# A change to a kernel

A Trainium2 kernel in raw Bass. Each change is traced through the code before it is run; then its result is given, and at the end why.

## The inputs

From the reference program:

~~~python
D_MODEL = 1024
BATCH = 1
SEQ = 256
DEPTH = 2
N_MIXERS = 2
HEAD_DIM = 64
N_HEADS = D_MODEL // HEAD_DIM
ATTN_WIDTH = N_HEADS * HEAD_DIM
ROPE_THETA = 10000.0
NORM_EPS = 1e-6
NSA_KV_HEADS = 2
NSA_GROUP = N_HEADS // NSA_KV_HEADS
NSA_KV_WIDTH = NSA_KV_HEADS * HEAD_DIM
NSA_BRANCHES = 3
CMP_LEN = 32
CMP_STRIDE = 16
CMP_HIDDEN = 256
SLC_LEN = 64
SLC_TOP = 16
WIN_LEN = 512
NSA_IN = ATTN_WIDTH + 6 * NSA_KV_WIDTH + ATTN_WIDTH + NSA_BRANCHES * N_HEADS
SLC_Q_BLOCK = 32
WIN_Q_BLOCK = 128
DIL_PATTERNS = ((128, 1), (512, 4), (2048, 16))
DIL_GROUP_HEADS = (N_HEADS - 2 * (N_HEADS // 3), N_HEADS // 3, N_HEADS // 3)
DIL_IN = 4 * ATTN_WIDTH
DIL_Q_BLOCK = 32
DEPTH_2 = 1
CONV_A_WIDTH = 512
CONV_A_K = 3
DN_HEADS = 8
DN_DK = 128
DN_DV = 128
DN_CONV_K = 5
CHUNK = 64
DN_QK = DN_HEADS * DN_DK
DN_VW = DN_HEADS * DN_DV
N_BRANCH = 2
D_FF = 2816
N_MOD = 9
EPS = 1e-6
IN_COLS = sum(SPLIT_SIZES)
SPLIT_OFFSETS = tuple(int(v) for v in np.cumsum(SPLIT_SIZES)[:-1])
def setup_inputs(seed=0):
    out = dict(first_inputs(seed))
    for name, value in second_inputs(seed + 1).items():
        if name != "x":
            out[name + "_2"] = value
    return out
def setup_inputs(seed=0):
    import zlib
    import numpy as np
    out = dict(_drawn_inputs(seed))
    spreads = {}
    factors = {'norm_g': 3.882,
     'ada_b': 3.415,
     'nsa_pe_k': 8.0,
     'nsa_pe_v': 7.076,
     'nsa_ck_w1': 3.04,
     'nsa_ck_w2': 2.987,
     'norm_ffn1_2': 5.51,
     'norm_mix_2': 2.919,
     'a_log_fwd_2': 2.958,
     'dn_norm_2': 63.535,
     'norm_ffn2_2': 21.918,
     'norm_final_2': 8.697}
    for name, (base, spread) in spreads.items():
        noise = np.random.default_rng([zlib.crc32(name.encode()), seed]).standard_normal(out[name].shape)
        drawn = base * np.exp(spread * noise) if base else spread * noise
        out[name] = jnp.asarray(drawn.astype(out[name].dtype))
    for name, factor in factors.items():
        out[name] = (out[name] * factor).astype(out[name].dtype)
    return out
~~~

## The kernel

This version passes the check below. Parts that the changes do not touch are left out, as marked.

~~~python
from contextlib import ExitStack
import numpy as np
import concourse.bass as bass
from concourse import mybir
P = 128
T = 256
TT = T // P
D = 1024
KC = D // P
NH, DH = 16, 64
G, HG = 2, 8
SCALE = DH ** -0.5
# ... lines 13 to 19 left out
EPS = 1e-6
# ... lines 21 to 39 left out
HALF = P // 2
def constants():
# ... lines 42 to 49 left out
    add("ident", np.eye(P))
    add("ones", np.ones((P, P)))
# ... lines 52 to 70 left out
    row, col = p[:, None] % HALF, np.arange(HALF)[None, :]
    add("ident_half", row == col)
    for lv in range(N_LEVELS):
        s = 1 << lv
        add(f"level_{lv}", (row // (2 * s) == col // (2 * s)) & (row // s != col // s))
# ... lines 76 to 220 left out
    w = A["w_in_2"][0]
    for j in range(6):
        s.append(gemm("qkv", j, w, 3 * CONV_A + 512 * j, 512, act))
    both = {0: ("dve", "act"), 1: ("dve", "act")}
    s.append(gemm("ba", 0, w, BA_AT, GATE_W, both))
    for j in range(3):
        s.append(gemm("ca", j, w, CONV_A * j, CONV_A, (act, act, dve)[j]))
    for j in range(2):
        s += [gemm("z", j, w, Z_AT + 512 * j, 512, act), ada(24 + j)]
    for j in range(4):
        s += [gemm("gate", j, w, BA_AT + GATE_W * (j + 1), GATE_W, act), ada(26 + j)]
    for j in range(2):
        s.append(gemm("a_out", j, A["w_a_out_2"][0], 512 * j, 512, dve, CONV_A // P))
    for j in range(2):
        s.append(gemm("b_out", j, A["w_b_out_2"][0], 512 * j, 512, dve))
    for j in range(2):
        s.append(gemm("mix_out", j, A["w_out_2"][0], 512 * j, 512, gated))
    ffn("ffn2", A["w_ffn2_up_2"][0], A["w_ffn2_down_2"][0], {})
    return s
def second_turns():
    t = turns("norm2", 4, "dve") + turns("ffn1_h", FFN_OUTS, "dve") + turns("norm3", 4, "dve")
    t += turns("qkv", 12) + turns("prod", 2) + turns("cab", 2, "dve") + turns("v", 4) + turns("grow", 1, "act")
    t += turns("y_b", 4, "dve") + turns("merged", 4, "dve")
    return t + turns("norm4", 4, "dve") + turns("ffn2_h", FFN_OUTS, "dve")
def turns(name, n, reader=None):
    return [(name, b, reader or ("act", "dve")[b % 2]) for b in range(n)]
def left_order(last_block):
    names = [("norm0", 4), ("nsa_o", 4), ("norm1", 4), ("dil_o", 4)]
    if last_block == 2:
        names += [("norm2", 4), ("ffn1_h", FFN_OUTS), ("norm3", 4), ("y_a", 2), ("y_b", 4), ("merged", 4),
                  ("norm4", 4), ("ffn2_h", FFN_OUTS)]
    return [(n, b) for n, k in names for b in range(k)]
class Chain:
    def __init__(self, eng, sem):
        self.eng, self.sem, self.n = eng, sem, 0
    def __call__(self, ins):
        self.mark(ins)
        self.wait()
    def mark(self, ins):
        self.n += 1
        ins.then_inc(self.sem, 1)
    def wait(self):
        self.eng.wait_ge(self.sem, self.n)
def build(nc, A, const_ap, out, last_block=2):
    ctx = ExitStack()
    with ctx:
        def sb(name, shape, dtype=F32):
            return ctx.enter_context(nc.sbuf_tensor(name, shape, dtype))
        def sem(name):
            return ctx.enter_context(nc.semaphore(name))
        const = sb("const", [P, CONST_TABLE.shape[1]])
        def C(name):
            a, b = CONST_AT[name]
            return const[:, a:b]
        ident, ones = C("ident"), C("ones")
        ring = sb("ring", [P, RING, UNIT])
        x = sb("x", [P, TT, D])
        xn = sb("xn", [P, TT, D])
        lhs_hi = sb("lhs_hi", [P, KC, T], F32R)
        lhs_lo = sb("lhs_lo", [P, KC, T], F32R)
        rows = sb("rows", [P, 3, P])
        cols = sb("cols", [P, 3, P])
        c_act = sb("c_act", [P, 2 * KC])
        ada_acc = sb("ada_acc", [P, SUMS, 512])
        mod_shift = sb("mod_shift", [P, 5, KC])
        mod_tmp = sb("mod_tmp", [P, 4])
        mod_scale = sb("mod_scale", [P, 5, KC])
        gate_row = sb("gate_row", [P, 2, D])
        y_gated = xn[:, 0, :].rearrange("p (t n) -> p t n", t=2)
# ... lines 290 to 295 stand in the diff
        w_parts = sb("w_parts", [P, 2 * SPLIT * UNIT], F32R)
        w_hi = w_parts[:, 0:SPLIT * UNIT].rearrange("p (s n) -> p s n", s=SPLIT)
        w_lo = w_parts[:, SPLIT * UNIT:].rearrange("p (s n) -> p s n", s=SPLIT)
        lane_mem = nc.alloc_sbuf_tensor_at("lane_mem", [P, 2 * SPLIT * UNIT], F32, offset=parts_at)
        up_hi = nc.alloc_sbuf_tensor_at("up_hi", [P, FC, T], F32R, offset=arena_at + 4 * UP_AT)
        up_lo = nc.alloc_sbuf_tensor_at("up_lo", [P, FC, T], F32R, offset=arena_at + 4 * (UP_AT + FC * T))
        bank = [ctx.enter_context(nc.psum_tensor(f"bank{i}", [P, 512], F32))[:, :] for i in range(8)]
        class Space:
            def __init__(self, at=0, memory=None, end=ARENA):
                self.at, self.memory, self.end = at, arena if memory is None else memory, end
            def take(self, *shape):
                n = 1
                for s in shape:
                    n *= s
                assert self.at + n <= self.end, (self.at, n)
                view = self.memory[:, self.at:self.at + n]
                self.at += n
                names = "abcd"[:len(shape)]
                if len(shape) > 1:
                    view = view.rearrange(f"p ({' '.join(names)}) -> p {' '.join(names)}",
                                          **dict(zip(names, shape)))
                return view
        landed = [sem(f"landed{i}") for i in range(RING)]
        pe_units = sem("pe_units")
        hi_ready = sem("hi_ready")
        lo_ready = {e: sem("lo_ready_" + e) for e in ("dve", "pool")}
        hi_used = sem("hi_used")
        parts_used = sem("parts_used")
        left_hi, left_lo = sem("left_hi"), sem("left_lo")
        ada_units = sem("ada_units")
        gemm_tile0 = sem("gemm_tile0")
        y_ready = [sem(f"y_ready{t}") for t in range(TT)]
        bank_free = {(e, t): sem(f"bank_free_{e}{t}") for e in ("dve", "act") for t in range(TT)}
        bank_free.update({("gated", t): y_ready[t] for t in range(TT)})
        turned = sem("turned")
        turn_read = {"dve": sem("turn_read_dve"), "act": sem("turn_read_act")}
        params_in = sem("params_in")
        x_in = sem("x_in")
        const_in = sem("const_in")
        cols_done = sem("cols_done")
        cols_ready = sem("cols_ready")
        c_ready = sem("c_ready")
        ada_summed = sem("ada_summed")
        mod_ready = sem("mod_ready")
        dve_chain = sem("dve_chain")
        act_chain = sem("act_chain")
        x_half, x_full = sem("x_half"), sem("x_full")
        x_scaled = sem("x_scaled")
        gained_half, gained_full = sem("gained_half"), sem("gained_full")
        half_squared, squared = sem("half_squared"), sem("squared")
        gained_mean, gained_rstd = sem("gained_mean"), sem("gained_rstd")
        scale_ready, shifted_left = sem("scale_ready"), sem("shifted_left")
        out_done = {e: sem("out_done_" + e) for e in ("dve", "act")}
        gain_in = sem("gain_in")
        squares = sem("squares")
        mean_ready = sem("mean_ready")
        rstd_ready = sem("rstd_ready")
        xn_ready = {"dve": sem("xn_ready_dve"), "act": sem("xn_ready_act")}
        stored = sem("stored")
        stages, ada_stage, gemm_stage = first_stages(A)
        if last_block == 2:
            stages += second_stages(A, ada_stage, gemm_stage)
        plan = Plan(stages)
        TURNS = turn_order(last_block)
        TURN_AT = {(n, b): i for i, (n, b, _) in enumerate(TURNS)}
        LEFT_AT = {key: i for i, key in enumerate(left_order(last_block))}
        def turn_bank(name, b=0):
            return bank[4 + TURN_AT[name, b] % 2]
        def turn_reader(name, b=0):
# ... lines 365 to 486 left out
        def turn(pe, name, b, blocks):
# ... lines 488 to 490 left out
            for src, kin, mout, col in blocks:
                mm = pe.transpose(bank[4 + i % 2][0:mout, col:col + kin], src, ident[0:kin, 0:kin])
# ... lines 493 to 546 left out
        def ada_sum(pe, n):
# ... lines 548 to 553 left out
            if n % 6 < 4:
                for c in range(4):
                    mm = pe.matmul(sums[:, c:c + 1], acc[:, c * P:(c + 1) * P], ones[:, 0:1],
                                   start=True, stop=True)
            else:
                for c in range(4):
                    r = 4 * n + c
                    mm = pe.matmul(bank[6][:, c * P:(c + 1) * P], ones, acc[:, c * P:(c + 1) * P],
# ... lines 562 to 578 left out
        def bias_pick(r):
            return ident[0:120, r:r + 1].broadcast_to([120, P])
# ... lines 581 to 614 left out
        def norm0_dve(dve, link):
# ... lines 616 to 619 left out
            dve.tensor_scalar(stat[:, 0, 1, :], stat[:, 0, 0, :], 1.0 / D, EPS, ALU.mult, ALU.add).then_inc(mean_ready, 1)
# ... lines 621 to 653 left out
        def stat_at(layer, field, tt, gained=False):
# ... lines 655 to 693 left out
        def square(act, layer, tt, half, gained=False):
# ... lines 695 to 717 left out
        def mean_dve(dve, layer, tt):
            dve.wait_ge(squared, 2 * layer + tt + 1)
            b = stat_at(layer, 1, tt)
            dve.tensor_scalar(b, b, stat_at(layer, 0, tt), EPS, ALU.add, ALU.add).then_inc(mean_ready, 1)
# ... lines 722 to 730 left out
        def row_scale_dve(dve, layer, tt, link):
# ... lines 732 to 734 left out
            if layer == 1:
                a, b, r2 = [stat_at(layer, f, tt, True) for f in range(3)]
                link(dve.tensor_scalar(b, b, a, r, ALU.add, ALU.mult))
                dve.tensor_scalar(b, b, r, EPS, ALU.mult, ALU.add).then_inc(gained_mean, 1)
                dve.wait_ge(gained_rstd, tt + 1)
                ins = dve.tensor_scalar(row_scale[:, tt, :], ident, r, r2, ALU.mult, ALU.mult)
            else:
                ins = dve.tensor_scalar(row_scale[:, tt, :], ident, r, None, ALU.mult)
# ... lines 743 to 873 left out
        class Attention:
# ... lines 875 to 920 left out
            def turn_probs(self, pe, j):
# ... lines 922 to 924 left out
                for b in range(3):
                    mm = pe.transpose(bank[2 + j % 2][:, b * P:(b + 1) * P],
                                      self.probs[:, j % 2, b * P:(b + 1) * P], ident)
# ... lines 928 to 1442 left out
        gained = dil_q.rearrange("p t h d -> p t (h d)")
        result = Space(UP_AT + 2 * FC * T).take(TT, D)
        first_gain, last_gain = dil_z[:, 0, :], gate_row[:, 1, :]
        GAINS = {1: (first_gain, 1, gained), 4: (last_gain, 2, result)}
        silu_done, h_ready = sem("silu_done"), sem("h_ready")
        ffn = Space(0)
        up_a, up_h = ffn.take(2, TT, 256), ffn.take(2, TT, 256)
        assert ffn.at <= UP_AT and UP_AT + 2 * FC * T <= ARENA
        def up_pair(b):
            return [u[:, 2 * b:2 * b + 2, :].rearrange("p c t -> p (c t)") for u in (up_hi, up_lo)]
        FFN_AT = {"ffn1": 0, "ffn2": 1}
        def ffn_dve(dve, name, layer, adas=()):
            base = 2 * FFN_OUTS * FFN_AT[name]
            for j in range(FFN_OUTS + 1):
                if j < FFN_OUTS:
                    stream_ahead("dve", name + "_up", j)
                    for tt in range(TT):
                        dve.wait_ge(silu_done, base + 2 * j + tt + 1)
                        if j >= 2:
                            await_turn(dve, name + "_h", j - 2)
                        dve.tensor_tensor(up_h[:, j % 2, tt, :], up_a[:, j % 2, tt, :],
                                          gemm_bank(name + "_up", j, tt)[:, 256:512],
                                          ALU.mult).then_inc(bank_free["dve", tt], 1)
                if 0 <= j - 1 < len(adas):
                    ada_collect_up_to(adas[j - 1] + 1)
                if j >= 1:
                    turned_left_dve(dve, name + "_h", [j - 1], up_pair)
            if adas:
                ada_collect_up_to(adas[-1] + 1)
            residual_half_dve(dve, layer)
        def ffn_act(act, name):
            for j in range(FFN_OUTS + 1):
                if j < FFN_OUTS:
                    for tt in range(TT):
                        await_output(act, name + "_up", j, tt)
                        act.activation(up_a[:, j % 2, tt, :], gemm_bank(name + "_up", j, tt)[:, 0:256],
                                       ACT.Silu).then_inc(silu_done, 1)
                if j >= 1:
                    turned_left_act(act, name + "_h", [j - 1], up_pair)
        def ffn_pe(pe, name, norm, adas=()):
            for j in range(FFN_OUTS + 1):
                if 0 < j < FFN_OUTS:
                    gemm(pe, name + "_up", j, from_lhs, norm, 512)
                if j < len(adas):
                    ada_sum(pe, adas[j])
                if j >= 1:
                    o = plan.outputs[name + "_up", j - 1][0]
                    for tt in range(TT):
                        pe.wait_ge(bank_free["dve", tt], plan.free_count("dve", tt, o))
                    turn(pe, name + "_h", j - 1, [(up_h[:, (j - 1) % 2, tt, h * P:(h + 1) * P], P, P, h * T + tt * P)
                                                  for h in range(2) for tt in range(TT)])
            gemm(pe, name + "_down", 0, from_up, name + "_h", 512, kc_total=FC)
        def from_up(k, tt):
            return up_hi[:, k, tt * P:(tt + 1) * P], up_lo[:, k, tt * P:(tt + 1) * P]
        mix = Space(0)
        qkT = mix.take(2 * DN_HEADS, T)
        under_z = Space(mix.at)
        z_gain = mix.take(TT, D)
        sig = mix.take(TT, 2, D)
        beta = mix.take(TT, 2 * DN_HEADS)
        beta_k = mix.take(TT, 2 * DN_HEADS)
        beta_near, beta_far = mix.take(TT, DN_HEADS), mix.take(TT, DN_HEADS)
        g_log = mix.take(TT, 2 * DN_HEADS)
        sp_x, sp_abs, sp_e, sp_u, sp_l = [mix.take(TT, 2 * DN_HEADS) for _ in range(5)]
        head_row = mix.take(4 * DN_HEADS)
        a_rate = mix.take(2 * DN_HEADS)
        dn_gain = mix.take(P)
        g_in = mix.take(TT, 2 * DN_HEADS)
        g_cum = mix.take(TT, 2 * DN_HEADS)
# ... lines 1512 to 1517 stand in the diff
        early = Space(mix.at)
        early_at = early.at = -(-early.at // 8) * 8
        tok = early.take(2, TT, 512)
        padded = early.take(2, 2, T + 4)
        conv_acc = early.take(2, 2, T)
        vT = early.take(DN_HEADS, T)
        sq = early.take(2, 2, T)
        ca_b, ca_c = under_z.take(TT, CONV_A), under_z.take(TT, CONV_A)
        pad_a = early.take(CONV_A // P, T + 2)
        acc_a = early.take(CONV_A // P, T)
        y_a_hi, y_a_lo = [nc.alloc_sbuf_tensor_at(name, [P, CONV_A // P, T], F32R,
                                                  offset=arena_at + 4 * (early_at + i * CONV_A // P * T))
                          for i, name in enumerate(("y_a_hi", "y_a_lo"))]
        def y_a_pair(b):
            return [y[:, 2 * b:2 * b + 2, :].rearrange("p c t -> p (c t)") for y in (y_a_hi, y_a_lo)]
        def y_a_chunks(b):
            return acc_a[:, 2 * b:2 * b + 2, :].rearrange("p c t -> p (c t)")
        v_hat = xn.rearrange("p t (h d) -> p t h d", h=DN_HEADS)
        y_b = qkT[:, 0:DN_HEADS, :].rearrange("p h (t d) -> p t h d", t=TT)
        pads_ready = sem("pads_ready")
        rows_in = sem("rows_in")
# ... lines 1539 to 1544 stand in the diff
        a_merged, b_gated, merged_ready = sem("a_merged"), sem("b_gated"), sem("merged_ready")
        def padded_out(b):
            return padded[:, b % 2, :, 2:T + 2]
        def mix_conv(dve, b, link):
            p = padded[:, b % 2, :, :]
            await_turns_read(dve, "qkv", [b])
            if b >= 2:
                dve.wait_ge(qkv_ready, b - 1)
            for tap in range(5):
                for h in range(2):
                    c = 2 * b + h
                    w = cols[:, 1, tap * (QKV // P) + c:tap * (QKV // P) + c + 1]
                    a, src = conv_acc[:, b % 2, h, :], p[:, h, tap:tap + T]
                    if tap == 0:
                        ins = dve.tensor_scalar(a, src, w, None, ALU.mult)
                    else:
                        ins = dve.scalar_tensor_tensor(a, src, w, a, ALU.mult, ALU.add)
                if tap < 4:
                    link(ins)
            ins.then_inc(conv_done, 1)
        def qkv_silu(act, b):
            act.wait_ge(conv_done, b + 1)
            dst = qkT[:, 2 * b:2 * b + 2, :] if b < 8 else vT[:, 2 * b - 16:2 * b - 14, :]
            act.activation(dst, conv_acc[:, b % 2, :, :], ACT.Silu).then_inc(qkv_ready, 1)
        def copy_padded(who, b):
            if turn_reader("qkv", b) == who:
                eng = ENG[who]
                await_turn(eng, "qkv", b)
                if b >= 2:
                    eng.wait_ge(conv_done, b - 1)
                copy(eng, padded_out(b), turn_bank("qkv", b).rearrange("p (h t) -> p h t", h=2)).then_inc(turn_read[who], 1)
        def mix_dve(dve, link):
            dve.memset(padded, 0.0)
            dve.memset(pad_a, 0.0).then_inc(pads_ready, 1)
            dve.wait_ge(pads_ready, 1)
            dve.wait_ge(rate_ready, 1)
            stream_end["dve"] = plan.outputs["a_out", 1][1][-1]
            for b in range(12):
                after = ("qkv", b // 2 + 1) if b < 10 else ("ba", 0)
                stream_ahead("dve", *after)
                copy_padded("dve", b)
                await_turn(dve, "qkv", b)
                stream_ahead("dve", *after, 2)
                mix_conv(dve, b, link)
                if b == 9:
                    for tt in range(TT):
                        await_output(dve, "ba", 0, tt)
                        dve.tensor_tensor(sp_x[:, tt, :], gemm_bank("ba", 0, tt)[:, 16:32], head_row[:, 16:32],
                                          ALU.add).then_inc(bank_free["dve", tt], 1)
                    for tt in range(TT):
                        dve.wait_ge(bank_free["dve", tt], plan.free_count("dve", tt, plan.outputs["ba", 0][0]))
                    dve.scalar_tensor_tensor(sp_abs, sp_x, -1.0, sp_x, ALU.mult, ALU.max).then_inc(sp_ready, 1)
            stream_ahead("dve", "ca", 0)
            dve.wait_ge(sp_exp, 1)
            dve.tensor_scalar(sp_u, sp_e, 1.0, None, ALU.add).then_inc(sp_sum, 1)
            dve.wait_ge(sp_sum, 1)
            link(dve.tensor_scalar(sp_abs, sp_u, -1.0, None, ALU.add))
            link(dve.tensor_tensor(sp_e, sp_e, sp_abs, ALU.subtract))
            dve.wait_ge(sp_ln, 1)
            link(dve.reciprocal(sp_u, sp_u))
            link(dve.tensor_tensor(sp_e, sp_e, sp_u, ALU.mult))
            link(dve.tensor_tensor(sp_l, sp_l, sp_e, ALU.add))
            link(dve.scalar_tensor_tensor(sp_l, sp_x, 0.0, sp_l, ALU.max, ALU.add))
            for tt in range(TT):
                ins = dve.scalar_tensor_tensor(g_log[:, tt, :], sp_l[:, tt, :], -1.0, a_rate, ALU.mult, ALU.mult)
            ins.then_inc(g_ready, 1)
            for tt in range(TT):
                await_output(dve, "ca", 2, tt)
                dve.wait_ge(bank_free["act", tt], plan.free_count("act", tt, plan.outputs["ca", 1][0]))
# ... lines 1614 to 1625 stand in the diff
            for tt in range(TT):
                dve.wait_ge(bank_free["act", tt], plan.free_count("act", tt, o))
            link(dve.tensor_tensor(beta_k[:, :, 8:16], beta_k[:, :, 0:8], beta[:, :, 8:16], ALU.mult))
            link(dve.tensor_tensor(beta_k[:, :, 0:8], beta_k[:, :, 0:8], beta[:, :, 0:8], ALU.mult))
            for tt in range(TT):
                near, far = slice(8 * tt, 8 * tt + 8), slice(8 - 8 * tt, 16 - 8 * tt)
                dve.tensor_copy(beta_near[:, tt, :], beta_k[:, tt, near])
                ins = dve.tensor_copy(beta_far[:, tt, :], beta_k[:, tt, far])
            link(ins)
            for b in range(2):
                if turn_reader("prod", b) == "dve":
                    await_turn(dve, "prod", b)
                    dve.tensor_copy(pad_a[:, 2 * b:2 * b + 2, 1:T + 1],
                                    turn_bank("prod", b).rearrange("p (h t) -> p h t", h=2)).then_inc(turn_read["dve"], 1)
            await_turns_read(dve, "prod", range(2))
            for tap in range(3):
                for c in range(4):
                    w = cols[:, 0, 88 + 4 * tap + c:89 + 4 * tap + c]
                    a, src = acc_a[:, c, :], pad_a[:, c, tap:tap + T]
                    if tap == 0:
                        ins = dve.tensor_scalar(a, src, w, None, ALU.mult)
                    else:
                        ins = dve.scalar_tensor_tensor(a, src, w, a, ALU.mult, ALU.add)
                link(ins)
            for b in range(2):
                await_turn(dve, "cab", b)
                dve.tensor_tensor(y_a_chunks(b), y_a_chunks(b), turn_bank("cab", b),
                                  ALU.mult).then_inc(turn_read["dve"], 1)
            stream_ahead("dve", "z", 0)
            for b in range(2):
                left_rest(dve, "y_a", b, y_a_chunks(b), y_a_pair)
            dve.wait_ge(k_len_ready, 2)
            for b in range(4):
                tt, hh = b // 2, 4 * (b % 2)
                await_turn(dve, "v", b)
                if turn_reader("v", b) == "act":
                    await_turns_read(dve, "v", [b])
                    src = v_hat[:, tt, hh:hh + 4, :]
                else:
                    src = turn_bank("v", b).rearrange("p (h d) -> p h d", h=4)
                ins = dve.tensor_tensor(v_hat[:, tt, hh:hh + 4, :], src,
                                        k_len[:, tt, hh:hh + 4].rearrange("p (h o) -> p h o", o=1).broadcast_to([P, 4, DN_D]),
                                        ALU.mult)
                if turn_reader("v", b) == "dve":
                    ins.then_inc(turn_read["dve"], 1)
                else:
                    link.mark(ins)
            stream_ahead("dve", "a_out", 0, 0)
            ada_collect_up_to(30)
            for j in range(2):
                for tt in range(TT):
                    await_output(dve, "a_out", j, tt)
                    s = sig[:, tt, 0, 512 * j:512 * (j + 1)]
                    dve.tensor_tensor(s, s, gemm_bank("a_out", j, tt)[:, :], ALU.mult).then_inc(bank_free["dve", tt], 1)
            delta_dve(dve, link)
            stream_end["dve"] = None
            for half in range(2):
                stream_ahead("dve", "b_out", 0, half - 1)
                turned_left_dve(dve, "y_b", (2 * half, 2 * half + 1))
            for j in range(2):
                for tt in range(TT):
                    await_output(dve, "b_out", j, tt)
                    s = sig[:, tt, 1, 512 * j:512 * (j + 1)]
                    dve.tensor_tensor(s, s, gemm_bank("b_out", j, tt)[:, :], ALU.mult).then_inc(bank_free["dve", tt], 1)
            for half in range(2):
                stream_ahead("dve", "mix_out", 0, half - 1)
                turned_left_dve(dve, "merged", (2 * half, 2 * half + 1))
            residual_half_dve(dve, 3)
        def read_rows(who):
# ... lines 1695 to 1697 left out
        def mix_act(act):
# ... lines 1699 to 1703 left out
                if b % 2 == 0:
                    for tt in range(TT):
                        await_output(act, "qkv", b // 2, tt)
                        if b >= 4:
                            await_turn(act, "qkv", b - 3)
                        act.copy(tok[:, (b // 2) % 2, tt, :], gemm_bank("qkv", b // 2, tt)[:, :]).then_inc(
                            bank_free["act", tt], 1)
                    stream_ahead("act", "qkv", b // 2, 2)
                if b >= 2:
                    copy_or_silu_act(act, b - 2)
            stream_ahead("act", "ba", 0, 2)
            copy_or_silu_act(act, 10)
            copy_or_silu_act(act, 11)
            o = plan.outputs["ba", 0][0]
            for tt in range(TT):
                act.wait_ge(bank_free["dve", tt], plan.free_count("dve", tt, o))
                act.activation(beta[:, tt, :], gemm_bank("ba", 0, tt)[:, 0:16], ACT.Sigmoid)
                act.activation(sig[:, tt, 0, 0:GATE_W - 32], gemm_bank("ba", 0, tt)[:, 32:GATE_W],
                               ACT.Sigmoid).then_inc(bank_free["act", tt], 1)
            for tt in range(TT):
                await_output(act, "ca", 0, tt)
                act.copy(ca_b[:, tt, :], gemm_bank("ca", 0, tt)[:, :]).then_inc(bank_free["act", tt], 1)
            act.wait_ge(sp_ready, 1)
            act.activation(sp_e, sp_abs, ACT.Exp, scale=-1.0).then_inc(sp_exp, 1)
            act.wait_ge(sp_sum, 1)
            act.activation(sp_l, sp_u, ACT.Ln).then_inc(sp_ln, 1)
            for tt in range(TT):
                await_output(act, "ca", 1, tt)
                act.copy(ca_c[:, tt, :], gemm_bank("ca", 1, tt)[:, :]).then_inc(bank_free["act", tt], 1)
            stream_ahead("act", "ca", 2)
            for p in range(8):
                act.wait_ge(qkv_ready, 8)
                if p >= 2:
                    act.wait_ge(qk_summed_pair, p - 1)
                act.activation(sq[:, p % 2, :, :], qkT[:, 2 * p:2 * p + 2, :], ACT.Square).then_inc(sq_ready, 1)
            for b in range(2):
                if turn_reader("prod", b) == "act":
                    await_turn(act, "prod", b)
                    act.copy(pad_a[:, 2 * b:2 * b + 2, 1:T + 1],
                             turn_bank("prod", b).rearrange("p (h t) -> p h t", h=2)).then_inc(turn_read["act"], 1)
            for tt in range(TT):
                await_output(act, "z", 0, tt)
                act.activation(z_gain[:, tt, 0:512], gemm_bank("z", 0, tt)[:, :], ACT.Silu).then_inc(bank_free["act", tt], 1)
            for b in range(2):
                await_turns_read(act, "cab", [b])
                left_round(act, y_a_chunks(b), y_a_pair(b)[0])
            read_turns("act", "v", lambda b: v_hat[:, b // 2, 4 * (b % 2):4 * (b % 2) + 4, :].rearrange("p h d -> p (h d)"), range(4))
            read_rows("act")
            for tt in range(TT):
                await_output(act, "z", 1, tt)
                act.activation(z_gain[:, tt, 512:1024], gemm_bank("z", 1, tt)[:, :], ACT.Silu).then_inc(bank_free["act", tt], 1)
            sig_all = sig.rearrange("p t g d -> p t (g d)")
            for j in range(4):
                at = GATE_W * (j + 1) - 32
                for tt in range(TT):
                    await_output(act, "gate", j, tt)
                    act.activation(sig_all[:, tt, at:at + GATE_W], gemm_bank("gate", j, tt)[:, 0:GATE_W],
                                   ACT.Sigmoid).then_inc(bank_free["act", tt], 1)
            stream_ahead("act", "a_out", 1)
            delta_act(act)
            act.wait_ge(d["y"], 2 * DN_HEADS)
            stream_end["act"] = None
            for half in range(2):
                stream_ahead("act", "b_out", 0, half - 1)
                turned_left_act(act, "y_b", (2 * half, 2 * half + 1))
            for half in range(2):
                stream_ahead("act", "mix_out", 0, half - 1)
                turned_left_act(act, "merged", (2 * half, 2 * half + 1))
        def copy_or_silu_act(act, b):
# ... lines 1773 to 1778 stand in the diff
            pool.tensor_scalar(qs, qk_sum[:, 0, :, :].rearrange("p t h -> p (t h)"), float(DN_D), None,
                               ALU.mult).then_inc(k_len_ready, 1)
            pool.tensor_tensor(k_len.rearrange("p t h -> p (t h)"), qk_sum[:, 1, :, :].rearrange("p t h -> p (t h)"),
                               C("half").broadcast_to([P, n]), ALU.pow).then_inc(k_len_ready, 1)
            pool.wait_ge(k_len_ready, 2)
            pool.tensor_tensor(qs, qs, C("minus_half").broadcast_to([P, n]), ALU.pow).then_inc(k_len_ready, 1)
            o = plan.outputs["z", 1][0]
            for tt in range(TT):
                pool.wait_ge(bank_free["act", tt], plan.free_count("act", tt, o))
                z = z_gain[:, tt, :].rearrange("p (h d) -> p h d", h=DN_HEADS)
                pool.tensor_tensor(z, z, dn_gain.rearrange("p (o d) -> p o d", o=1).broadcast_to([P, DN_HEADS, DN_D]),
                                   ALU.mult).then_inc(z_gained, 1)
            delta_pool(pool)
            for j in range(2):
                for tt in range(TT):
                    o = plan.outputs["b_out", j][0]
                    pool.wait_ge(bank_free["dve", tt], plan.free_count("dve", tt, o))
                    a = sig[:, tt, 0, 512 * j:512 * (j + 1)]
                    pool.tensor_tensor(a, a, sig[:, tt, 1, 512 * j:512 * (j + 1)], ALU.add).then_inc(merged_ready, 1)
            residual_half_pool(pool, 3)
            rstd_pool(pool, 3)
        def mix_pe(pe):
            def qkv_turns(j):
                o = plan.outputs["qkv", j][0]
                for tt in range(TT):
                    pe.wait_ge(bank_free["act", tt], plan.free_count("act", tt, o))
                for b in (2 * j, 2 * j + 1):
                    turn(pe, "qkv", b, [(tok[:, j % 2, tt, (2 * (b % 2) + h) * P:(2 * (b % 2) + h + 1) * P], P, P,
                                         h * T + tt * P) for h in range(2) for tt in range(TT)])
            for j in range(1, 6):
                gemm(pe, "qkv", j, from_lhs, "norm3", 512)
                qkv_turns(j - 1)
            gemm(pe, "ba", 0, from_lhs, "norm3", GATE_W)
            qkv_turns(5)
            for j in range(3):
                gemm(pe, "ca", j, from_lhs, "norm3", 512)
            pe.wait_ge(g_ready, 1)
            pe.wait_ge(mod_ready, 24)
            for tt in range(TT):
                for d, m in ((0, "cum_fwd"), (1, "cum_bwd")):
                    pe.matmul(bank[6][:, tt * 16 + d * 8:tt * 16 + d * 8 + 8], C(m), g_log[:, tt, d * 8:d * 8 + 8],
# ... lines 1820 to 1833 stand in the diff
                pe.wait_ge(bank_free["dve", tt], plan.free_count("dve", tt, o))
            for b in range(2):
                turn(pe, "prod", b, [(ca_c[:, tt, (2 * b + h) * P:(2 * b + h + 1) * P], P, P, h * T + tt * P)
                                     for h in range(2) for tt in range(TT)])
# ... lines 1838 to 1843 stand in the diff
            pe.wait_ge(qkv_ready, 12)
            for b in range(4):
                tt, hh = b // 2, 4 * (b % 2)
                turn(pe, "v", b, [(vT[:, hh + h, tt * P:(tt + 1) * P], P, P, h * P) for h in range(4)])
            turn(pe, "grow", 0, [(g_cum[:, tt, :], P, 16, tt * P) for tt in range(TT)])
            gemm(pe, "z", 1, from_lhs, "norm3", 512)
            ada_sum(pe, 25)
            for j in range(4):
                gemm(pe, "gate", j, from_lhs, "norm3", GATE_W)
                ada_sum(pe, 26 + j)
            for j in range(2):
                gemm(pe, "a_out", j, lambda k, tt: [y[:, k, tt * P:(tt + 1) * P] for y in (y_a_hi, y_a_lo)], "y_a", 512,
                     kc_total=CONV_A // P)
            delta_pe(pe)
            turn_tokens(pe, "y_b", lambda tt, c: y_b[:, tt, c, :], range(4))
            for j in range(2):
                gemm(pe, "b_out", j, from_lhs, "y_b", 512)
            for b in range(4):
                pe.wait_ge(merged_ready, 2 if b < 2 else 4)
                turn_tokens(pe, "merged", lambda tt, c: sig[:, tt, 0, c * P:(c + 1) * P], [b])
            gemm(pe, "mix_out", 0, from_lhs, "merged", 512)
            into_norm(pe, 3, from_lhs, "merged")
        LV = N_LEVELS - 1
        ROUNDS = DN_HEADS // 4
        ORDER = ((0, 0), (1, 0), (0, 1), (1, 1))
        TOP, BOTTOM = slice(0, HALF), slice(HALF, P)
        class Lane:
            def __init__(self, n, space):
                self.bank = bank[4 * n:4 * n + 4]
                at = space.at
                self.decay = space.take(2, 2, 3, P)
                under = Space(at, space.memory, space.at)
                self.u_near, self.u_far = under.take(2, TT, P), under.take(2, TT, P)
                self.mix = space.take(2, 2, 3, P)
                self.far = space.take(2, 2, P)
                at = space.at
                self.coupling = space.take(2, 2 * TT, P)
                under = Space(at, space.memory, space.at)
                self.rhs, self.o = under.take(2, TT, P), under.take(2, TT, P)
                self.blocks = space.take(8, HALF)
                at = space.at
                self.level = space.take(2, 8, HALF)
                self.inverse = Space(at, space.memory, space.at).take(2, 2 * TT, P)
                self.X, self.Y = space.take(8, HALF), space.take(8, HALF)
                self.LX = space.take(8, HALF)
                self.LX6 = self.LX[:, 0:2 * TT, :]
        lanes = [Lane(0, Space(0, lane_mem[:, :], 2 * SPLIT * UNIT)), Lane(1, Space(mix.at))]
        d_names = ["rows", "shifted", "decay", "products", "system", "mixed", "blocks", "level", "first", "first_turned",
                   "first_x", "lx", "lx_copied", "x_stepped", "y_stepped", "x_updated", "y_updated", "lx6", "lx6_copied",
                   "corner", "inverse", "z_near", "u_near", "w", "rhs", "z_far", "u_far", "o", "o_scaled",
                   "squared", "mean", "rms", "y"]
        d = {n: sem("delta_" + n) for n in d_names}
        def head(r, n, a=0):
            return 4 * r + 2 * n + a
        def at_head(r, n, a):
            return 4 * r + 2 * a + n + 1
        def at_lane(r, n):
            return 2 * r + n + 1
        def at_level(r, n, s):
            return 2 * LV * r + 2 * (s - 1) + n + 1
        def masked_level(r, n, s):
            return 2 * (LV + 1) * r + 2 * s + n + 1
        def rows_bank(L, a):
            return L.bank[3 - a]
        def in_halves(pe, out, left, right):
            for m in range(8):
                for half in (TOP, BOTTOM):
                    mm = pe.matmul(out[half, m * HALF:(m + 1) * HALF], left[half, m, :], right(half, m),
                                   start=True, stop=True)
            return mm
        def delta_pe(pe):
# ... lines 1915 to 1920 left out
            for r in range(ROUNDS):
                for n, a in ORDER:
# ... lines 1923 to 1925 left out
                    for dr in range(2):
                        c = dr * DN_HEADS + head(r, n, a)
                        mm = pe.matmul(rows_bank(L, a)[:, dr * T:(dr + 1) * T], ident[0:16, c:c + 1].broadcast_to([16, P]),
# ... lines 1929 to 1945 left out
                for n, L in enumerate(lanes):
                    pe.wait_ge(d["first"], at_lane(r, n))
                    in_halves(pe, L.bank[0], L.Y, lambda half, m: ident[half, half]).then_inc(d["first_turned"], 1)
# ... lines 1949 to 2010 left out
                for n, L in enumerate(lanes):
                    pe.wait_ge(d["u_far"], at_lane(r, n))
                    for a in range(2):
                        near, far = L.u_near[:, a, :, :], L.u_far[:, a, :, :]
                        for tt, terms in enumerate((((0, 0, near[:, 0, :]), (1, 2, near[:, 1, :]), (1, 0, far[:, 0, :])),
                                                    ((1, 1, near[:, 1, :]), (0, 2, near[:, 0, :]), (0, 1, far[:, 1, :])))):
                            c = (2 * a + tt) * P
                            for i, (dr, blk, u) in enumerate(terms):
                                mm = pe.matmul(L.bank[1][:, c:c + P], L.mix[:, a, dr, blk, :], u,
# ... lines 2020 to 2029 left out
        def delta_dve(dve, link):
# ... lines 2031 to 2033 left out
            for r in range(ROUNDS):
# ... lines 2035 to 2057 left out
                def mixed(n, a):
                    L, kq = lanes[n], lanes[n].bank[1]
                    dve.tensor_tensor(L.mix[:, a, 0, :, :], kq[:, 0:3 * P].rearrange("p (b i) -> p b i", b=3),
                                      L.decay[:, a, 0, :, :], ALU.mult)
                    dve.tensor_tensor(L.mix[:, a, 1, 0:2, :], kq[:, 0:2 * P].rearrange("p (b i) -> p b i", b=2),
                                      L.decay[:, a, 1, 0:2, :], ALU.mult)
                    dve.tensor_tensor(L.mix[:, a, 1, 2, :], kq[:, 3 * P:4 * P], L.decay[:, a, 1, 2, :],
# ... lines 2065 to 2109 left out
                for n, L in enumerate(lanes):
                    h = head(r, n)
                    dve.wait_ge(d["squared"], at_lane(r, n))
                    dve.tensor_scalar(y_ms[:, h:h + 2, :], y_ss[:, h:h + 2, :], 1.0 / DN_D, EPS, ALU.mult,
# ... lines 2114 to 2313 left out
        def _(pe):
            pe.wait_ge(params_in, 16 * (len(param_rows(A)) + 5))
            pe.transpose(bank[7][:, 0:100], rows[0:100, 0, :], ident[0:100, 0:100])
            pe.transpose(bank[7][:, P:P + 120], rows[0:120, 1, :], ident[0:120, 0:120])
            pe.transpose(bank[7][:, 2 * P:2 * P + 120], rows[0:120, 2, :], ident[0:120, 0:120]).then_inc(cols_done, 1)
# ... lines 2319 to 2367 left out
~~~

## The check

Each version is built for the chip and then run in the instruction-level simulator with its race detector on. The run must end, and the outputs must be finite and agree with the reference within bounds. A version can fail by a data race, a semaphore race, a deadlock, NaN or inf, wrong values, a read of memory that it has not written, or a refusal by the build. The simulator fills memory that was never written with NaN and refuses most reads of bytes that still belong to an earlier tile.

## Change 1, to the kernel above

~~~diff
--- before.py
+++ after.py
@@ -290,6 +290,7 @@
         left_tmp = sb("left_tmp", [P, 2, 512])
         stat = sb("stat", [P, 7, 3, TT])
         row_scale = sb("row_scale", [P, TT, P])
+        one_column = sb("one_column", [P, 31])
         arena_at = -(-nc.sbuf_base // 32) * 32
         arena = sb("arena", [P, ARENA])
         parts_at = -(-nc.sbuf_base // 32) * 32
@@ -1512,6 +1513,7 @@
         g_off = mix.take(2 * DN_HEADS)
         g_rows = mix.take(T)
         qk_sum = mix.take(2, TT, DN_HEADS)
+        qk_rows = mix.take(T)
         k_len = mix.take(TT, DN_HEADS)
         q_scale = mix.take(TT, DN_HEADS)
         y_ss, y_ms, y_r = [mix.take(DN_HEADS, TT) for _ in range(3)]
@@ -1539,6 +1541,8 @@
         rate_ready, z_ready, z_gained = sem("rate_ready"), sem("z_ready"), sem("z_gained")
         conv_done, qkv_ready = sem("conv_done"), sem("qkv_ready")
         sq_ready, qk_summed_pair, qk_sum_read = sem("sq_ready"), sem("qk_summed_pair"), sem("qk_sum_read")
+        qk_rows_read, qk_turned = sem("qk_rows_read"), sem("qk_turned")
+        column_cleared, column_set = sem("column_cleared"), sem("column_set")
         k_len_ready = sem("k_len_ready")
         sp_ready, sp_exp, sp_sum, sp_ln = sem("sp_ready"), sem("sp_exp"), sem("sp_sum"), sem("sp_ln")
         g_ready, g_summed, g_cum_ready = sem("g_ready"), sem("g_summed"), sem("g_cum_ready")
@@ -1614,12 +1618,14 @@
                 dve.tensor_tensor(ca_c[:, tt, :], ca_c[:, tt, :], gemm_bank("ca", 2, tt)[:, :],
                                   ALU.mult).then_inc(bank_free["dve", tt], 1)
             dve.wait_ge(qk_summed_pair, 8)
-            dve.tensor_scalar(qk_sum.rearrange("p a t h -> p (a t h)"), bank[7][:, 0:32], EPS, None,
-                              ALU.add).then_inc(qk_sum_read, 1)
+            dve.tensor_scalar(qk_rows[0:16, :], bank[7][0:16, 0:T], EPS, None, ALU.add).then_inc(qk_rows_read, 1)
             dve.wait_ge(g_summed, 1)
             dve.tensor_copy(g_cum.rearrange("p t c -> p (t c)"), bank[6][:, 0:32])
             dve.tensor_scalar(g_in.rearrange("p t c -> p (t c)"), bank[6][:, 0:32], -1.0, None, ALU.mult)
             dve.tensor_copy(g_off, bank[6][:, 32:48]).then_inc(g_cum_ready, 1)
+            dve.wait_ge(qk_turned, 1)
+            dve.tensor_copy(qk_sum.rearrange("p a t h -> p t a h"),
+                            bank[7][:, T:T + 32].rearrange("p (t a h) -> p t a h", t=TT, a=2)).then_inc(qk_sum_read, 1)
             dve.wait_ge(qk_sum_read, 1)
             link(dve.reciprocal(beta_k[:, :, 0:8], qk_sum[:, 1, :, :]))
             o = plan.outputs["ba", 0][0]
@@ -1773,6 +1779,9 @@
             copy_padded("act", b)
             qkv_silu(act, b)
         def mix_pool(pool):
+            pool.memset(one_column[:, :], 0.0).then_inc(column_cleared, 1)
+            pool.wait_ge(column_cleared, 1)
+            pool.memset(one_column[:, 15:16], 1.0).then_inc(column_set, 1)
             pool.wait_ge(qk_sum_read, 1)
             n = TT * DN_HEADS
             qs = q_scale.rearrange("p t h -> p (t h)")
@@ -1820,14 +1829,13 @@
                               start=True, stop=True)
             pe.matmul(bank[6][:, 32:40], C("after"), g_log[:, 0, 0:8], start=True, stop=True)
             pe.matmul(bank[6][:, 40:48], C("before"), g_log[:, 1, 8:16], start=True, stop=True).then_inc(g_summed, 1)
+            pe.wait_ge(column_set, 1)
             for p in range(8):
                 pe.wait_ge(sq_ready, p + 1)
                 for h in range(2):
                     c = 2 * p + h
-                    for tt in range(TT):
-                        col = (c // 8) * 16 + tt * 8 + c % 8
-                        mm = pe.matmul(bank[7][:, col:col + 1], sq[:, p % 2, h, tt * P:(tt + 1) * P], ones[:, 0:1],
-                                       start=True, stop=True)
+                    mm = pe.matmul(bank[7][0:16, 0:T], one_column[:, 15 - c:31 - c], sq[:, p % 2, h, :],
+                                   start=(c == 0), stop=(c == 15))
                 mm.then_inc(qk_summed_pair, 1)
             o = plan.outputs["ca", 2][0]
             for tt in range(TT):
@@ -1838,6 +1846,11 @@
             for b in range(2):
                 turn(pe, "cab", b, [(ca_b[:, tt, (2 * b + h) * P:(2 * b + h + 1) * P], P, P, h * T + tt * P)
                                     for h in range(2) for tt in range(TT)])
+            pe.wait_ge(qk_rows_read, 1)
+            for tt in range(TT):
+                mm = pe.transpose(bank[7][:, T + tt * 16:T + tt * 16 + 16], qk_rows[0:16, tt * P:(tt + 1) * P],
+                                  ident[0:16, 0:16])
+            mm.then_inc(qk_turned, 1)
             gemm(pe, "z", 0, from_lhs, "norm3", 512)
             pe.wait_ge(g_cum_ready, 1)
             ada_sum(pe, 24)
~~~

### Trace

1. Hunks in order.
 - `one_column`: new SBUF tensor [128, 31] fp32.
 - `qk_rows = mix.take(T)`: 256 fp32 per partition in the mix space; later views move up 1 KiB.
 - Four semaphores: `qk_rows_read`, `qk_turned`, `column_cleared`, `column_set`.
 - `mix_dve`: the `qk_sum` read of bank 7 becomes a [16, 256] read into `qk_rows`. After `g_cum_ready` comes a wait on `qk_turned`, then a copy of bank 7 columns 256 to 287 into `qk_sum`.
 - `mix_pool`: two memsets of `one_column` with a wait between.
 - `mix_pe`, sums: 32 one-column matmuls become 16 accumulating matmuls into bank 7 [0:16, 0:256], behind a `column_set` wait.
 - `mix_pe`, after the `cab` turns: wait on `qk_rows_read`, two transposes into bank 7, increment of `qk_turned`.

2. `one_column` writes. The first memset clears 31 columns and increments `column_cleared`; Pool waits for 1; the second sets column 15 and increments `column_set`. The wait orders the overlapping writes, and PE waits for `column_set` 1 before its first read. All 31 columns are written.

3. Slices. For c = 0, `one_column[:, 15:31]` has its 1 at local column 0. For c = 7 the slice is 8:24, with its 1 at column 7. For c = 15 it is 0:16, with its 1 at column 15. Each stationary operand is [128, 16] and each moving operand `sq[:, p % 2, h, :]` is [128, 256], so the output [16, 256] takes 1 KiB of one 2 KiB bank. Row c receives head c's sum; the other rows receive zero.

4. Does accumulation survive? `start=(c == 0)` is issued once and the fifteen others add. The Trainium skill's PSUM page says a first matmul clears the written bits of the whole bank in the quadrants it writes, while later ones accumulate where bits are set. No other matmul stands inside the p loop, and MATMULs complete in program order. The accumulated values are correct.

5. Reuse of `sq`. ACT waits `qk_summed_pair` at p - 1 before writing slot p % 2. For p = 2 that is 1, raised by the second matmul of pair 0. At p = 7 it waits for 6, which pair 5 raises. Both slots are protected.

6. Layout. Row c = 8a + h. Transposing rows 0:16 for token block tt places a·8 + h at column 256 + 16·tt + 8a + h. The copy reads `p (t a h) -> p t a h` and writes `qk_sum` permuted to t, a, h: [128, 2, 2, 8] on both sides. EPS is added once, before the transpose. `ident[0:16, 0:16]` matches a [16, 128] source, and the output is fp32 on 128 partitions. The values agree with the old sums.

7. Bank 7 ordering. DVE reads columns 0:256 after `qk_summed_pair` 8. PE writes columns 256:288 after `qk_rows_read` 1, which is attached to that DVE read. DVE reads again after `qk_turned` 1, attached to the last transpose. These accesses cannot collide. `qk_rows` has its writer before the transposes, under the same semaphore.

8. Could the later DVE read of bank 7 meet the delta phase, which uses banks 4 to 7 for lane 1? DVE waits on `qk_sum_read` itself before `left_rest(dve, "y_a", ...)`, and the `a_out` product takes that operand before `delta_pe`. The waits inside `gemm` are left out, but the data dependence places the read earlier. No fault is visible there.

9. Can DVE's new wait be satisfied? DVE now stops at `dve.wait_ge(qk_turned, 1)`. Everything below it on DVE waits behind it, including `for b in range(2): if turn_reader("prod", b) == "dve": ... .then_inc(turn_read["dve"], 1)`.

10. What must PE do to reach the increment? After the sums it waits on `bank_free["dve", tt]` for `ca` 2. DVE supplies that before its `qk_summed_pair` wait, so it passes. Then come `prod` 0, `prod` 1, `cab` 0, `cab` 1, and only then `pe.wait_ge(qk_rows_read, 1)` and the two transposes.

11. Turn banks. `turn_bank` is `bank[4 + TURN_AT[name, b] % 2]`, and the list reads `turns("prod", 2) + turns("cab", 2, "dve")`. Let `prod` 0 be index k. Then `prod` 1 is k + 1, `cab` 0 is k + 2 and `cab` 1 is k + 3. `cab` 0 reuses the bank of `prod` 0, and `cab` 1 that of `prod` 1. The default reader is `("act", "dve")[b % 2]`: `prod` 0 goes to ACT, `prod` 1 to DVE.

12. Does ACT free `prod` 0? Its last `sq` trip needs `qk_summed_pair` 6, then it copies `prod` 0 into `pad_a`. Nothing there depends on `qk_turned`. `cab` 0 can proceed.

13. Does DVE free `prod` 1? Its copy lies after the `qk_turned` wait, `qk_sum_read`, the reciprocal and the `beta` products. `qk_turned` comes from transposes queued behind `cab` 1. `cab` 1 cannot overwrite its bank before DVE has read `prod` 1. The wait inside `turn` stands in left-out lines, but two banks with `turn_read` counters per reader exist for exactly this reuse.

14. The cycle has values: PE stands at `cab` 1 waiting for the DVE read of `prod` 1; DVE stands at `qk_turned` ≥ 1 with the value 0. ACT cannot break it, since reader and waiter are both DVE. Formerly DVE needed only `qk_summed_pair` and `g_summed`, both raised before the `prod` turns, so it reached the copy.

15. Pool. It waits on `qk_sum_read`, which comes after `qk_turned`, so it stalls too. Its new memsets stand before that wait, so `column_set` is not part of the cycle.

16. Space. `one_column` adds 124 bytes and `qk_rows` 1024 bytes per partition. The totals cannot be formed from the printed lines, and the growth is small. Operands are legal: Pool touches only SBUF, and PE writes fp32 PSUM.

17. Weighing. The arithmetic, layout and bank 7 ordering hold. The certain fault on every schedule is the cycle between DVE's `qk_turned` wait and PE's `cab` 1 turn. Only if `turn` lacked its reuse wait would this become a race, which the two-bank scheme with `turn_read` makes unlikely. The forecast is a deadlock.

Verdict before the run: it deadlocks (chance of passing: 3 in 100).

### Result

The version deadlocked.

~~~text
DeadlockException: Deadlock detected!
simulate(): machine quiescent with 31 timeline(s) still parked — deadlock:
  core 0 I-10954: parked on SemWait { wait: SyncWait { sync_type: semaphore, id: 123, ant_name: Some("turn_read_dve"), wait_mode: sem_ge_imm, wait_value: Some(22), wait_reg: None }, receive_overhead_ns: 29 }
  core 0 I-2408: parked on SemWait { wait: SyncWait { sync_type: semaphore, id: 102, ant_name: Some("landed2"), wait_mode: sem_ge_imm, wait_value: Some(912), wait_reg: None }, receive_overhead_ns: 4 }
  core 0 I-3462: parked on SemWait { wait: SyncWait { sync_type: semaphore, id: 201, ant_name: Some("qk_sum_read"), wait_mode: sem_ge_imm, wait_value: Some(1), wait_reg: None }, receive_overhead_ns: 35 }
[cut]
~~~

## Trying a fix

Steps 9 to 14 found it. The printed `turn_read_dve` wait for 22 is likely PE's reuse wait in `turn` for `cab` 1; `qk_sum_read` at 1 is Pool's. `landed2` at 912 is likely starved behind them. The list is cut before any `qk_turned` line. The transposes must precede `cab`.

~~~diff
--- before.py
+++ after.py
@@ -1844,14 +1844,15 @@
                 turn(pe, "prod", b, [(ca_c[:, tt, (2 * b + h) * P:(2 * b + h + 1) * P], P, P, h * T + tt * P)
                                      for h in range(2) for tt in range(TT)])
+            pe.wait_ge(qk_rows_read, 1)
+            for tt in range(TT):
+                mm = pe.transpose(bank[7][:, T + tt * 16:T + tt * 16 + 16], qk_rows[0:16, tt * P:(tt + 1) * P],
+                                  ident[0:16, 0:16])
+            mm.then_inc(qk_turned, 1)
             for b in range(2):
                 turn(pe, "cab", b, [(ca_b[:, tt, (2 * b + h) * P:(2 * b + h + 1) * P], P, P, h * T + tt * P)
                                     for h in range(2) for tt in range(TT)])
-            pe.wait_ge(qk_rows_read, 1)
-            for tt in range(TT):
-                mm = pe.transpose(bank[7][:, T + tt * 16:T + tt * 16 + 16], qk_rows[0:16, tt * P:(tt + 1) * P],
-                                  ident[0:16, 0:16])
-            mm.then_inc(qk_turned, 1)
             gemm(pe, "z", 0, from_lhs, "norm3", 512)
             pe.wait_ge(g_cum_ready, 1)
+            pe.wait_ge(qk_sum_read, 1)
             ada_sum(pe, 24)
             pe.wait_ge(qkv_ready, 12)
~~~

PE now raises `qk_turned` before `cab`, needing only DVE's `qk_rows_read`, so DVE can reach its `prod` 1 copy. The added `qk_sum_read` wait restores what `g_cum_ready` used to cover, the last read of bank 7, before `ada_sum`; DVE raises it without needing anything PE issues later. No count or space total changes. A fault hidden behind the deadlock, in the delta phase or in left-out lines, remains the main risk. Chance of passing: 88 in 100.

The patched version passed the check.

The pass confirms that `qk_turned` can now be met. Moving the transposes ahead of `cab` cures the fault and keeps the whole change. The added `qk_sum_read` wait is more order than the cycle needed: it guesses at the `sums` operand in the left-out lines of `ada_sum`. The try's sentence that the transposes must precede `cab` is too strict: the cycle closes at `cab` 1, and `cab` 0 needs only ACT's read of `prod` 0, so it gives up its place ahead of the transposes without need. The patched version was not run on a chip.

## Why change 1 failed

The rule comes from the code's own waits: a wait can be met only if its increment does not stand, in another in-order queue, behind something that the waiting engine supplies later. Before the change, DVE's path to its copy of `prod` 1 used only PE work issued before the `cab` turns, so the bank was always freed. The patched order has that property again, since the transposes that raise `qk_turned` now stand before the `cab` turns, and the sums that `qk_rows_read` rests on stand before `prod`. A chip, not run, would hang too: semaphore waits that nothing can satisfy, which the Trainium skill's hang page lists as a usual cause.

The trace in hindsight. The forecast of the trace was right and the cause is the real one. Steps 9 to 14 decided it, with step 11 naming the bank shared by `prod` 1 and `cab` 1 and step 13 the DVE copy that cannot be reached. One step overstates: step 14 says "Formerly DVE needed only `qk_summed_pair` and `g_summed`". On the way to the copy DVE also waited on `qk_sum_read`, which it raises itself, on `bank_free["act", tt]` for `ba`, and on the `prod` 1 turn; all could be met, so the conclusion stands. Step 13 rested on the reuse wait inside `turn`, which is left out; the parked `turn_read_dve` wait supports it. The pass of the patched version bears out steps 4 to 6 in the simulator. It bears out steps 7 and 8 there too. Step 17's race was conditional and did not arise.

To carry over. When a result gains a round trip between two in-order queues, check that the producer's added instructions stand before any turn that needs a bank the waiting engine has yet to read after its new wait.
